# A change to a kernel

A Trainium2 kernel in Tile. Each change is traced through the code before it is run; then its result is given, and at the end why.

## The inputs

From the reference program:

~~~python
D_MODEL = 1024
BATCH = 1
SEQ = 2048
DEPTH = 1
GLA_HEADS = 4
GLA_VAL_WIDTH = D_MODEL // 2
GLA_DV = GLA_VAL_WIDTH // GLA_HEADS
GLA_DK = GLA_DV // 2
GLA_KEY_WIDTH = GLA_HEADS * GLA_DK
GLA_GATE_RANK = 16
GLA_TAU = 16.0
GLA_CHUNK = 64
ATT_WIDTH = D_MODEL - GLA_VAL_WIDTH
ATT_HEAD_DIM = 64
ATT_HEADS = ATT_WIDTH // ATT_HEAD_DIM
ROT_DIM = ATT_HEAD_DIM // 4
ROPE_THETA = 500000.0
DILATED_PATTERNS = ((128, 1), (512, 4), (2048, 16))
MIX_WIDTH = GLA_VAL_WIDTH + ATT_WIDTH
IN_WIDTH = 2 * GLA_KEY_WIDTH + 2 * GLA_VAL_WIDTH + 2 * GLA_GATE_RANK + 3 * ATT_WIDTH
MOE_GROUPS = 4
MOE_EXPERTS_PER_GROUP = 8
MOE_N_EXPERTS = MOE_GROUPS * MOE_EXPERTS_PER_GROUP
MOE_TOP_K = 2
MOE_D_FF = D_MODEL // 2
MOE_BLOCK = 128
EPS = 1e-6
NEG_INF = -1e30
kernel_name = 'hybrid_gla_dilated_attn_hier_moe'
_drawn_inputs = setup_inputs
def setup_inputs(seed: int = 0) -> dict:
    key = jax.random.key(seed)
    ks = jax.random.split(key, 18)
    def nrm(k, shape, scale):
        return jax.random.normal(k, shape, jnp.float32) * scale
    return {
        'x': nrm(ks[0], (BATCH, SEQ, D_MODEL), 1.0),
        'norm1_w': 1.0 + nrm(ks[1], (DEPTH, D_MODEL), 0.02),
        'w_in': nrm(ks[2], (DEPTH, D_MODEL, IN_WIDTH), D_MODEL ** -0.5),
        'gla_fwd_gate_w': nrm(ks[3], (DEPTH, GLA_GATE_RANK, GLA_KEY_WIDTH), GLA_GATE_RANK ** -0.5),
        'gla_fwd_gate_b': nrm(ks[4], (DEPTH, GLA_KEY_WIDTH), 0.1),
        'gla_bwd_gate_w': nrm(ks[5], (DEPTH, GLA_GATE_RANK, GLA_KEY_WIDTH), GLA_GATE_RANK ** -0.5),
        'gla_bwd_gate_b': nrm(ks[6], (DEPTH, GLA_KEY_WIDTH), 0.1),
        'gla_norm_w': 1.0 + nrm(ks[7], (DEPTH, GLA_DV), 0.02),
        'w_out': nrm(ks[8], (DEPTH, MIX_WIDTH, D_MODEL), MIX_WIDTH ** -0.5),
        'norm2_w': 1.0 + nrm(ks[9], (DEPTH, D_MODEL), 0.02),
        'router_group_w': nrm(ks[10], (DEPTH, D_MODEL, MOE_GROUPS), D_MODEL ** -0.5),
        'router_group_b': nrm(ks[11], (DEPTH, MOE_GROUPS), 0.01),
        'router_expert_w': nrm(ks[12], (DEPTH, MOE_GROUPS, D_MODEL, MOE_EXPERTS_PER_GROUP), D_MODEL ** -0.5),
        'router_expert_b': nrm(ks[13], (DEPTH, MOE_GROUPS, MOE_EXPERTS_PER_GROUP), 0.01),
        'expert_w_gate': nrm(ks[14], (DEPTH, MOE_N_EXPERTS, D_MODEL, MOE_D_FF), D_MODEL ** -0.5),
        'expert_w_up': nrm(ks[15], (DEPTH, MOE_N_EXPERTS, D_MODEL, MOE_D_FF), D_MODEL ** -0.5),
        'expert_w_down': nrm(ks[16], (DEPTH, MOE_N_EXPERTS, MOE_D_FF, D_MODEL), MOE_D_FF ** -0.5),
        'final_norm_w': 1.0 + nrm(ks[17], (D_MODEL,), 0.02),
    }
def setup_inputs(seed=0):
    import zlib
    import numpy as np
    out = dict(_drawn_inputs(seed))
    spreads = {}
    factors = {'router_group_b': 4.781, 'router_expert_b': 3.526, 'final_norm_w': 2.877}
    for name, (base, spread) in spreads.items():
        noise = np.random.default_rng([zlib.crc32(name.encode()), seed]).standard_normal(out[name].shape)
        drawn = base * np.exp(spread * noise) if base else spread * noise
        out[name] = __import__('jax').numpy.asarray(drawn.astype(out[name].dtype))
    for name, factor in factors.items():
        out[name] = (out[name] * factor).astype(out[name].dtype)
    return out
~~~

## The kernel

This version passes the check below. Parts that the changes do not touch are left out, as marked.

~~~python
import math
from contextlib import ExitStack
from itertools import zip_longest
import numpy as np
import concourse.bass as bass
import concourse.tile as tile
from concourse import mybir
from concourse.bass import ds
from concourse.masks import make_identity
from concourse._compat import with_exitstack
F32 = mybir.dt.float32
F32R = mybir.dt.float32r
BF16 = mybir.dt.bfloat16
I32 = mybir.dt.int32
# ... lines 15 to 17 left out
ALU = mybir.AluOpType
AX = mybir.AxisListType
PSUM = bass.MemoryType.PSUM
DRAM = bass.MemoryType.DRAM
P = 128
S = 2048
D = 1024
KD = D // P
NQ = 4
TQ = S // NQ
EPS = 1e-6
NEG = -1e30
NE = 32
NWIDE = 16
# ... lines 32 to 38 stand in the diff
ATT_LAG = 4
LEAD = 3
NFIX = 1
CUTS = 2
FRONT = 4
YSB = 3
# ... lines 45 to 51 stand in the diff
EARLY_LOW = {1: 14, 2: 15, 3: 15}
NRAW, NSPL, CRAW = 8, 4, 6
PPB = 5
PSS, PSO, PSG = 4, 1, 2
C_GQ, C_GK, C_GV, C_GG, C_LR = 0, 256, 512, 1024, 1536
C_AQ, C_AK, C_AV = 1568, 2080, 2592
def f32(ap):
    return ap.bitcast(F32)
def host_constants():
    t = np.arange(S, dtype=np.float32)
    inv = np.float32(500000.0) ** (-(np.arange(0, 16, 2, dtype=np.float32) / np.float32(16)))
    ang = t[:, None] * inv.astype(np.float32)[None, :]
    cos, sin = np.cos(ang).T.astype(np.float32), np.sin(ang).T.astype(np.float32)
    one, zero = np.ones((48, S), np.float32), np.zeros((48, S), np.float32)
    ropec = np.tile(np.concatenate([cos, cos, one], 0), (2, 1))
# ... lines 67 to 75 left out
def tile_trunk(ctx, tc, x, norm1_w, w_in, gfw, gfb, gbw, gbb, gnw, w_out, norm2_w, rgw, rgb, rew, reb,
               ewg, ewu, ewd, fnw, ropec, ropes, amask, out):
    nc = tc.nc
    V, A, G, T, SY = nc.vector, nc.scalar, nc.gpsimd, nc.tensor, nc.sync
# ... lines 80 to 82 left out
    uS = [scratch("uhi", (NQ - 2, P, KD * TQ)), scratch("ulo", (NQ - 2, P, KD * TQ))]
    qS = scratch("q", (8, 130, S))
    khS, klS = scratch("khi", (8, 64, S)), scratch("klo", (8, 64, S))
    vS = scratch("v", (S, 512))
    gvS = scratch("gv", (S, 512))
    ggS = scratch("gg", (S, 512))
    gqS = scratch("gq", (256, S))
    gkS = scratch("gk", (256, S))
    lrS = scratch("lr", (96, S))
    lseS = scratch("lse", (3, 8, S))
    attS = scratch("att", (512, S))
    glaS = scratch("gla", (S, 512))
    hS = scratch("h", (S, D))
    uS2 = scratch("u2", (S, D))
    xS = scratch("xlist", (2, NE))
    cp = ctx.enter_context(tc.tile_pool(name="cp", bufs=1, reuse_waits="tile"))
    ident = cp.tile([P, P], F32, name="ident")
    make_identity(nc, ident)
    mhalf = cp.tile([P, 16], F32, name="mhalf")
    V.memset(mhalf, -0.5)
    xr = x[0]
    by_class = lambda t: t.rearrange("(l c) n -> c l n", c=16)
    def row_bcast(w, n):
        return bass.AP(tensor=w.tensor, offset=w.offset, ap=[[0, P], [1, n]])
# ... lines 107 to 111 left out
    def split(dst_hi, dst_lo, src, low=None):
        A.copy(dst_hi, src)
        (low or V).tensor_tensor(dst_lo, src, f32(dst_hi), op=ALU.subtract)
    def w_stat(pm, u, w, m0, m, cuts=1):
        ps = pm.tile([P, 512], F32, name="psm")
        (uh, ul), (wh, wl) = u, w
        for c in range(cuts):
            ts = slice(512 // cuts * c, 512 // cuts * (c + 1))
            for k in range(KD):
                T.matmul(ps[:m, ts], wh[:, k, m0:m0 + m], uh[:, k, ts], start=(k == 0), stop=False)
                T.matmul(ps[:m, ts], wh[:, k, m0:m0 + m], ul[:, k, ts], start=False, stop=False)
                T.matmul(ps[:m, ts], wl[:, k, m0:m0 + m], uh[:, k, ts], start=False, stop=(k == KD - 1))
        return ps
    def x_stat(pm, u, w, i, n):
        ps = pm.tile([P, 512], F32, name="psm")
        (uh, ul), (wh, wl) = u, w
        sl = slice(i * P, (i + 1) * P)
        for k in range(KD):
            T.matmul(ps[:, :n], uh[:, k, sl], wh[:, k, :n], start=(k == 0), stop=False)
            T.matmul(ps[:, :n], uh[:, k, sl], wl[:, k, :n], start=False, stop=False)
            T.matmul(ps[:, :n], ul[:, k, sl], wh[:, k, :n], start=False, stop=(k == KD - 1))
# ... lines 133 to 135 left out
    def block(p, b):
        if p == 2:
            return (lambda t: t[:, b::16]), (lambda t: duo(t, b)), am[:, 768:896], 0
        st, c, j, nj = (1, 0, b, 16) if p == 0 else (4, *divmod(b, 4), 4)
# ... lines 140 to 143 left out
    def joint_lse(half, pS, tiles):
        hs = slice(4 * half, 4 * half + 4)
# ... lines 146 to 149 left out
        V.tensor_tensor(V_l, V_l, mine(nm), op=ALU.subtract)
        ps = pS.tile([P, 512], F32, name="psS")
# ... lines 152 to 157 left out
        yield
# ... lines 159 to 164 left out
        yield
# ... lines 166 to 172 left out
        V.tensor_tensor(R, R, M[:, None, :].to_broadcast([64, 3, P]), op=ALU.subtract)
# ... lines 174 to 176 left out
        yield
        A.activation(Z, Z, AF.Ln)
        V.tensor_tensor(Z, Z, M, op=ALU.add)
# ... lines 180 to 183 left out
        yield
    with ExitStack() as ca:
# ... lines 186 to 189 left out
        def load_w(pool, c0, n, low=None):
            wh = pool.tile([P, KD, pool_w[pool]], F32R, name="wh")[:, :, :n]
            wl = pool.tile([P, KD, pool_w[pool]], F32R, name="wl")[:, :, :n]
# ... lines 193 to 197 left out
        with ExitStack() as c1:
# ... lines 199 to 204 left out
            U, XT, POW = {}, {}, {}
# ... lines 206 to 247 left out
                ct = [ev.tile([P, 512], F32, name=n) for n in ("cs", "sn")]
# ... lines 249 to 257 left out
            for i in range(4):
# ... lines 259 to 262 left out
                nxt = norm_tile(0, i + 1) if i < 3 else None
                turn_tile(0, i, xs)
                xs = nxt
            for q in range(NQ):
                cs, sn = rope_load(q)
# ... lines 268 to 334 left out
        with ExitStack() as c2:
            wp = c2.enter_context(tc.tile_pool(name="wp", bufs=2, reuse_waits="tile"))
# ... lines 337 to 399 left out
            def maxima(h):
                aq, kk = MX.pop(h)
                for p in range(3):
                    for b0 in range(0, 16, 2):
# ... lines 404 to 406 left out
                        for i in range(2):
                            qa, ka, _, _ = block(p, b0 + i)
# ... lines 409 to 414 left out
                        for i in range(2):
# ... lines 416 to 422 left out
                            V.tensor_tensor_reduce(st[:, :n], o, ma, scale=-0.125, scalar=3e38, op0=ALU.add, op1=ALU.min,
                                                   accum_out=nm[:, col:col + 1])
                            je = sp.tile([P, 256], BF16, name="je", bufs=2)
                            A.activation(je[:, :n], st[:, :n], AF.Exp, bias=nm[:, col:col + 1], scale=-1.0,
                                         accum_out=zt[:, col:col + 1])
# ... lines 428 to 444 left out
            nxt = load_w(wp, *jobs[0][1:3])
            for n, (q, c0, nc_, dst, d0) in enumerate(jobs):
# ... lines 447 to 455 left out
                if n + 1 < len(jobs):
                    nxt = load_w(wp, *jobs[n + 1][1:3])
# ... lines 458 to 472 left out
    with ExitStack() as cb:
# ... lines 474 to 510 left out
        ATT, VAL, OUTS = {}, {}, {}
# ... lines 512 to 521 left out
        def att_scores(h, p, blocks):
# ... lines 523 to 536 left out
            for e, b in enumerate(blocks):
                ks, qs, _, _ = block(p, b)
# ... lines 539 to 546 left out
        def att_values(h, p, blocks, pts):
# ... lines 548 to 555 left out
            for e, b in enumerate(blocks):
# ... lines 557 to 560 left out
                cs = lambda k: slice(None) if p == 0 else slice(b // 4, 4 * k, 4)
# ... lines 562 to 573 left out
        def att_out(h):
            po, _ = OUTS.pop(h)
# ... lines 576 to 643 left out
        def gla_prep(g):
# ... lines 645 to 648 left out
            for i4 in range(4):
                sl = quarters()[i4]
# ... lines 651 to 665 left out
        def gla_scan(g):
# ... lines 667 to 673 left out
            for n8 in range(0, 31, GC):
# ... lines 675 to 687 left out
                yield
            GD[g] = qd, ki, v, ss
        def gla_out(g):
            qd, ki, v, ss = GD.pop(g)
            cols = slice(128 * g, 128 * g + 128)
            def scores(i4):
                sc = psG.tile([P, 8, 64], F32, name="psg")
                for n in range(8):
                    nn = 8 * i4 + n
                    for r in (slice(0, 64), slice(64, 128)):
# ... lines 698 to 701 left out
            def values(i4, at):
# ... lines 703 to 713 left out
                A.copy(oe, po)
# ... lines 715 to 721 left out
            def gated(oe, sg):
                vr = gs.tile([P, 4], F32, name="vr")
                o2 = gs.tile([P, P], F32, name="o2", bufs=1)
                for i in range(4):
                    A.activation(o2, oe[:, i], AF.Square, accum_out=vr[:, i:i + 1])
                V.tensor_scalar(vr, vr, 1.0 / P, EPS, op0=ALU.mult, op1=ALU.add)
                G.tensor_tensor(vr, vr, mhalf[:, 0:4], op=ALU.pow)
# ... lines 729 to 733 left out
            yield
            done = None
            for i4 in range(4):
                sg = gate_load(i4)
                nxt = scores(i4 + 1) if i4 < 3 else None
                yield
                oe = values(i4, as_)
                as_ = nxt
                if done:
                    A.dma_start(*done)
                yield
# ... lines 745 to 747 left out
                yield
            A.dma_start(*done)
        def both(a, b):
            live = [a, b]
            while live:
                for x in list(live):
                    try:
                        next(x)
                        yield
                    except StopIteration:
                        live.remove(x)
        def gla_ready(g):
            if g < 4:
                if g:
                    yield from gla_decay(g, psG)
                yield from gla_prep(g)
        def all_gla():
# ... lines 765 to 767 left out
            for _ in range(GLA_WAIT):
                yield
            yield from gla_ready(0)
            for g in range(4):
                yield from gla_scan(g)
                if g < 3:
                    gla_load(g + 1)
                yield from both(gla_out(g), gla_ready(g + 1))
# ... lines 776 to 782 left out
        for n, _ in enumerate(attention()):
            if n in (2, 8, 14, 20):
                next(work3, None)
            cred += GLA_RATE
            while cred >= 1:
                next(work2, None)
                cred -= 1
        for _ in work2:
            pass
    cg.close()
    dp = ctx.enter_context(tc.tile_pool(name="dp", bufs=1, side="right", reuse_waits="tile"))
    iota32 = dp.tile([P, NE], F32, name="iota32")
    G.iota(iota32, pattern=[[1, NE]], base=0, channel_multiplier=0, allow_small_or_imprecise_dtypes=True)
    iotar = dp.tile([P, ROWS], F32, name="iotar")
    G.iota(iotar, pattern=[[1, ROWS]], base=0, channel_multiplier=0, allow_small_or_imprecise_dtypes=True)
    tok1 = dp.tile([P, 16], F32, name="tok1")
    G.iota(tok1, pattern=[[P, 16]], base=1, channel_multiplier=1, allow_small_or_imprecise_dtypes=True)
    eid = dp.tile([P, 32], F32, name="eid")
    pos = dp.tile([P, 32], F32, name="pos")
    cw = dp.tile([P, 32], F32, name="cw")
    cnt = dp.tile([P, NE], F32, name="cnt")
    key = dp.tile([P, NE], F32, name="key")
    order = dp.tile([1, NE], U32, name="order")
    idx = dp.tile([P, NE + NGRP], I32, name="idx")
    ids = dp.tile([P, NE], I32, name="ids")
    wtab = dp.tile([P, NE], F32, name="wtab")
    idso = dp.tile([CAPX, NWIDE], I32, name="idso")
# ... lines 810 to 816 stand in the diff
    seq = [0] + narrow[:FRONT]
    del narrow[:FRONT]
    close = [w for w in reversed(wide[:-1]) if (w + 1) % 4][:len(wide) - len(narrow)]
    for w in wide:
        seq.append(w)
        if w not in close:
            seq.append(narrow.pop(0))
    seq += range(NE - NLAST, NE)
    todo = []
    for n, r in enumerate(seq):
        todo += [("up", r, 0), ("up", r, 1)]
        if n:
            todo += [("dn", seq[n - 1], 0), ("dn", seq[n - 1], 1)]
        todo += [("up", r, 2), ("up", r, 3)]
    todo += [("dn", seq[-1], 0), ("dn", seq[-1], 1)]
    rw = ctx.enter_context(tc.tile_pool(name="rw", bufs=1, side="right", reuse_waits="tile"))
    RAW, CH, DL, regs, used = {}, {}, {}, {}, set()
    spool = {}
    def raw_slot(n, dt=F32):
        return (rw if n < CRAW else spool["wk"]).tile([P, 4, 512], dt, name=f"raw{n}")
    def split_slots(n):
        return [(spool["wk"] if n else rw).tile([P, 4, 512], F32R, name=f"{w}{n}") for w in ("whi", "wlo")]
    def raw_load(i):
        kind, r, c = todo[i]
        if r >= NFIX and r not in regs:
            regs[r] = SY.value_load(order[0:1, r:r + 1], min_val=0, max_val=NE - 1)
        part = lambda w: w[0][ds(regs[r], 1) if r >= NFIX else slice(r, r + 1)].rearrange("o (c k p) f -> p (o c) k f", p=P, k=2)[:, c]
        raw = RAW[i] = raw_slot(i % NRAW)
        if kind == "up":
            one = SY.dma_start(raw[:, 0:2], part(ewg))
            DL[i] = SY.dma_start(raw[:, 2:4], part(ewu)).ins
        else:
            one = SY.dma_start(raw.rearrange("p (k n) f -> p k (n f)", k=2), part(ewd))
            DL[i] = one.ins
        if i >= NRAW:
            tc.add_manual_dep(one.ins, DL[i - (LQ if i > NRAW + LEAD or i < NRAW + 2 else LQ0)].name, mybir.DependencyInfo(mybir.DependencyClass.Sync, mybir.DependencyReason.DATA))
    def done(i):
        used.add(i)
        while len(RAW) < len(todo) and len(RAW) - NRAW in used:
            raw_load(len(RAW))
    def parts(i, high, low=None):
        raw = RAW[i]
        hi, lo = split_slots(i % NSPL)
        (A.copy if high is A else high.tensor_copy)(hi, raw)
        CH[todo[i]] = hi, lo, [f32(hi), f32(lo)] if todo[i][1] == seq[0] else [raw]
        def lower():
            low.tensor_tensor(lo, raw, f32(hi), op=ALU.subtract)
            if todo[i][1] >= NWIDE or todo[i][1] == seq[0]:
                done(i)
        return lower
    with ExitStack() as cc:
        wo = cc.enter_context(tc.tile_pool(name="wo", bufs=1, reuse_waits="tile"))
        mp = cc.enter_context(tc.tile_pool(name="mp", bufs=2, reuse_waits="tile"))
        rs_ = cc.enter_context(tc.tile_pool(name="rs", bufs=2, reuse_waits="tile"))
        pco = cc.enter_context(tc.tile_pool(name="pco", bufs=4, space=PSUM, reuse_waits="tile"))
        pct = cc.enter_context(tc.tile_pool(name="pct", bufs=2, space=PSUM, reuse_waits="tile"))
        pcr = cc.enter_context(tc.tile_pool(name="pcr", bufs=2, space=PSUM, reuse_waits="tile"))
        n2b = wo.tile([P, D], F32, name="n2b")
        A.dma_start(n2b, row_bcast(norm2_w, D))
        wr = wo.tile([P, KD, 64], F32, name="wr")
# ... lines 877 to 883 left out
        A.dma_start(rb[:, 0:4], row_bcast(rgb, 4))
        A.dma_start(rb[:, 4:36], row_bcast(reb, 32))
        upper = wo.tile([P, P], BF16, name="upper")
        V.memset(upper, 1.0)
        G.affine_select(out=upper, in_=upper, pattern=[[1, P]], compare_op=ALU.is_gt, fill=0.0, base=0,
                        channel_multiplier=-1)
# ... lines 890 to 895 left out
        eint = wo.tile([P, 1], I32, name="eint")
        G.iota(eint, pattern=[[0, 1]], base=0, channel_multiplier=1)
        kint = wo.tile([P, 1], I32, name="kint")
        V.tensor_scalar(kint, eint, 5, 1, op0=ALU.arith_shift_right, op1=ALU.bitwise_and)
        V.tensor_scalar(eint, eint, 31, None, op0=ALU.bitwise_and)
# ... lines 901 to 905 left out
        V.tensor_scalar(first, ecol, float(NFIX), 2e6, op0=ALU.is_lt, op1=ALU.mult)
        V.tensor_tensor(first, first, ecol, op=ALU.subtract)
# ... lines 908 to 916 left out
        C = {}
        def mix_load(i):
            t0 = i * P
            at = mp.tile([P, 4, P], F32, name="at")
            gl = mp.tile([P, 512], F32, name="gl")
            SY.dma_start(gl, by_class(glaS)[i])
            (SY if i > 1 else A).dma_start(at, attS[:, t0:t0 + P].rearrange("(j p) t -> p j t", p=P))
            xt = mp.tile([P, D], F32, name="xt2")
            C["x"] = SY.dma_start(xt, by_class(xr)[i]).ins
            mh = mp.tile([P, KD, P], F32R, name="mh")
            ml = mp.tile([P, KD, P], F32R, name="ml")
# ... lines 928 to 933 left out
        def mix_out(i):
            t0 = i * P
            xt, mh, ml = C.pop(i)
            po = [pco.tile([P, 512], F32, name="po") for _ in range(2)]
            for k in range(KD):
# ... lines 939 to 942 left out
                for n in range(2):
                    T.matmul(po[n], ml[:, k], WO[k][:, 0, 512 * n:512 * n + 512], start=False, stop=(k == KD - 1))
            h = mp.tile([P, D], F32, name="h", bufs=1)
            for n in range(2):
                V.tensor_tensor(h[:, 512 * n:512 * n + 512], po[n], xt[:, 512 * n:512 * n + 512], op=ALU.add)
            SY.dma_start(hS[t0:t0 + P, :], h)
            u2 = mp.tile([P, D], F32, name="u2")
            junk = mp.tile([P, D], BF16, name="junk", bufs=1)
            sq = rs_.tile([P, 1], F32, name="sq", bufs=4)
            for n in range(2):
                sl = slice(512 * n, 512 * n + 512)
                V.tensor_tensor(u2[:, sl], h[:, sl], n2b[:, sl], op=ALU.mult)
            A.activation(junk, h, AF.Square, accum_out=sq)
            V.tensor_scalar(sq, sq, 1.0 / D, EPS, op0=ALU.mult, op1=ALU.add)
            C["pow", i] = G.tensor_tensor(sq, sq, mhalf[:, 0:1], op=ALU.pow).ins
            C[i] = u2, sq
        def route_in(i):
            u2, sq = C.pop(i)
            uT = mp.tile([P, KD, P], F32, name="uT", bufs=1)
            for hf in range(2):
# ... lines 963 to 966 left out
                (A.copy if hf else V.tensor_copy)(uT[:, 4 * hf:4 * hf + 4], ps)
            A.activation(u2, u2, AF.Copy, scale=sq)
            SY.dma_start(uS2[i * P:i * P + P, :], u2)
            C[i] = uT, sq
        def route(i):
            uT, sq = C.pop(i)
            pr = pcr.tile([P, 512], F32, name="pr")
            for k in range(KD):
                T.matmul(pr[64 * (k % 2):64 * (k % 2) + 64, P:2 * P], wr[:, k], uT[:, k], start=(k < 2), stop=(k >= KD - 2),
                         skip_group_check=True)
            lt = rs_.tile([P, P], F32, name="lt")
            A.copy(lt, pr[:, P:2 * P])
            T.matmul(pr[:, 0:36], lt, pick, start=True, stop=True, skip_group_check=True)
            V.scalar_tensor_tensor(lg[:, i, 0:4], pr[:, 0:4], sq, rb[:, 0:4], op0=ALU.mult, op1=ALU.add)
            V.scalar_tensor_tensor(lg[:, i, 8:40], pr[:, 4:36], sq, rb[:, 4:36], op0=ALU.mult, op1=ALU.add)
# ... lines 982 to 1001 left out
            A.activation(ge, lg[:, i, 0:4], AF.Exp, bias=ngm, accum_out=gz)
            td = rs_.tile([P, 1], F32, name="td")
            V.tensor_tensor(td, tmx[:, i, 1:2], tmx[:, i, 0:1], op=ALU.subtract)
            C["exp", i] = A.activation(td, td, AF.Exp).ins
# ... lines 1006 to 1009 left out
            for kk in range(2):
                a_ = 2 * i + kk
                V.tensor_scalar(oh[:, a_], iota32, tf[:, kk:kk + 1], None, op0=ALU.is_equal)
                V.tensor_tensor(ohsum[:, a_ + 1], ohsum[:, a_], oh[:, a_], op=ALU.add)
                V.tensor_scalar(va[:, kk, 0], iota32, tf[:, kk:kk + 1], tok1[:, i:i + 1], op0=ALU.is_equal, op1=ALU.mult)
                V.tensor_scalar(va[:, kk, 1], iota32, tf[:, kk:kk + 1], cw[:, a_:a_ + 1], op0=ALU.is_equal, op1=ALU.mult)
            C[i] = va
        def place(i):
            pk = pcr.tile([P, 512], F32, name="pr")
            ohr = rs_.tile([P, 2, ROWS], F32, name="ohr")
            two = slice(2 * i, 2 * i + 2)
            T.matmul(pk[:, 0:64], ones, ohsum[:, two].rearrange("p a e -> p (a e)"), start=True, stop=False)
            T.matmul(pk[:, 0:64], upper, oh[:, two].rearrange("p a e -> p (a e)"), start=False, stop=True)
            for kk in range(2):
                a_ = 2 * i + kk
                jk = rs_.tile([P, NE], F32, name="jk")
                V.scalar_tensor_tensor(jk, pk[:, 32 * kk:32 * kk + 32], 1.0, oh[:, a_], op0=ALU.mult, op1=ALU.mult,
                                       accum_out=pos[:, a_:a_ + 1])
                V.tensor_scalar(ohr[:, kk], iotar, pos[:, a_:a_ + 1], None, op0=ALU.is_equal)
            C[i] = C[i], ohr
        def tabulate(i):
            va, ohr = C.pop(i)
# ... lines 1032 to 1036 left out
        def ranks():
# ... lines 1038 to 1042 left out
            V.scalar_tensor_tensor(kcol, pc[:, 32:33], 32.0, ecol, op0=ALU.mult, op1=ALU.subtract)
            V.scalar_tensor_tensor(key, pc[:, 0:NE], 32.0, iota32, op0=ALU.mult, op1=ALU.subtract)
# ... lines 1045 to 1047 left out
            A.copy(cnt, pc[:, 0:NE])
            jr = rs_.tile([P, NE], F32, name="jr")
            rcol = rs_.tile([P, 1], F32, name="rcol")
            V.scalar_tensor_tensor(jr, key, kcol, onef, op0=ALU.is_gt, op1=ALU.mult, accum_out=rcol)
            for e in range(2):
                V.tensor_scalar(perm[e], iota32, rcol, kind[:, e:e + 1], op0=ALU.is_equal, op1=ALU.mult)
# ... lines 1054 to 1070 left out
        pi = pcr.tile([P, 512], F32, name="pr")
        pw = pct.tile([P, 4, P], F32, name="pst2").rearrange("p a n -> p (a n)")
        for e, ps in ((0, pi), (1, pw)):
            T.matmul(ps[:, 0:NE], tabs[:, 0:P], perm[e], start=True, stop=True)
            T.matmul(ps[0:CAPX, NE:NE + NWIDE], tabs[:, P:ROWS], perm[e][:, 0:NWIDE], start=True, stop=True)
        V.tensor_scalar(idx[:, 0:NE], pi[:, 0:NE], -1.0, 0.0, op0=ALU.add, op1=ALU.max)
        io = rs_.tile([CAPX, NWIDE], F32, name="io")
        V.tensor_scalar(io, pi[0:CAPX, NE:NE + NWIDE], -1.0, 0.0, op0=ALU.add, op1=ALU.max)
        for e in range(P // CAPX):
            V.tensor_copy(idx[CAPX * e:CAPX * e + CAPX, NE:NE + NGRP],
                          io.rearrange("p (g e) -> p e g", e=P // CAPX)[:, e])
        def past(dst, src, base):
            none = rs_.tile([P, NE], F32, name="none")
            none = none[0:dst.shape[0], 0:dst.shape[1]]
            V.tensor_scalar(none, src, 0.0, float(NOROW), op0=ALU.is_equal, op1=ALU.mult)
            V.tensor_tensor(dst, none, base, op=ALU.add)
        past(ids, pi[:, 0:NE], idx[:, 0:NE])
# ... lines 1088 to 1095 stand in the diff
        wk = ce.enter_context(tc.tile_pool(name="wk", bufs=1, reuse_waits="tile"))
        spool["wk"] = wk
        xq = ce.enter_context(tc.tile_pool(name="xq", bufs=2, reuse_waits="tile"))
        hq = ce.enter_context(tc.tile_pool(name="hq", bufs=2, reuse_waits="tile"))
        pg = ce.enter_context(tc.tile_pool(name="pg", bufs=6, space=PSUM, reuse_waits="tile"))
        po_ = ce.enter_context(tc.tile_pool(name="po_", bufs=1, space=PSUM, reuse_waits="tile"))
        ptp = ce.enter_context(tc.tile_pool(name="ptp", bufs=1, space=PSUM, reuse_waits="tile"))
        XT, XW, XG, UP, HM, HW, DN = {}, {}, {}, {}, {}, {}, {}
        EW = P // CAPX
        def gather(r):
            XG[r] = xq.tile([P, D], F32, name="xg")
            G.indirect_dma_start(out=XG[r], out_offset=None, in_=uS2[:],
                                 in_offset=bass.IndirectOffsetOnAxis(ap=idx[:, r:r + 1], axis=0))
            if r < NWIDE and r % EW == 0:
                b = NE + r // EW
                XG[b] = xq.tile([P, D], F32, name="xg2", bufs=1)
                G.indirect_dma_start(out=XG[b], out_offset=None, in_=uS2[:],
                                     in_offset=bass.IndirectOffsetOnAxis(ap=idx[:, b:b + 1], axis=0))
        def turn(b, hf):
            xg = XG[b]
            ps = ptp.tile([P, 4, P], F32, name="pse")
            for j in range(4):
                T.transpose(ps[:, j, :], xg[:, (4 * hf + j) * P:(4 * hf + j + 1) * P], ident)
            return ps
        def feed(r, hf):
            if hf == 0:
                XT[r] = [xq.tile([P, KD, P], F32R, name=n) for n in ("xh", "xl")]
            sl = slice(4 * hf, 4 * hf + 4)
            xh, xl = XT[r]
            split(xh[:, sl], xl[:, sl], turn(r, hf))
        def feed_side(r, hf):
# ... lines 1127 to 1129 left out
            if hf == 0:
                XW[b] = xq.tile([P, KD, P], F32, name="xw", bufs=1)
            A.copy(XW[b][:, 4 * hf:4 * hf + 4], turn(b, hf))
# ... lines 1133 to 1139 left out
        def up(r, c):
            xh, xl = XT[r]
            if c == 0:
                UP[r] = [pg.tile([P, 512], F32, name="pg") for _ in range(2)]
                UP[r].append(po_.tile([P, 512], F32, name="po") if r < NWIDE else None)
            pgt = UP[r]
            hi, lo, raw = CH.pop(("up", r, c))
            for n in range(2):
                for kk in range(2):
                    k = 2 * c + kk
                    T.matmul(pgt[n], xh[:, k], hi[:, 2 * n + kk], start=(k == 0), stop=False)
                    T.matmul(pgt[n], xl[:, k], hi[:, 2 * n + kk], start=False, stop=False)
                    T.matmul(pgt[n], xh[:, k], lo[:, 2 * n + kk], start=False, stop=(k == KD - 1))
            if pgt[2] is not None:
                xw = XW[NE + r // EW]
                rows = slice(CAPX * (r % EW), CAPX * (r % EW) + CAPX)
                side(pgt[2], lambda kk: xw[:, 2 * c + kk, rows], raw, lambda n, kk: 2 * n + kk, c == 0, c == 3)
                if r != seq[0]:
                    done(todo.index(("up", r, c)))
        yw4 = hq.tile([P, D], F32, name="yw", bufs=1)
        def hidden(r):
            del XT[r]
            g_, u_, o_ = UP.pop(r)
            hm = hq.tile([P, 512], F32, name="hm")
# ... lines 1164 to 1166 left out
            if o_ is not None:
                tg = hq.tile([CAPX, 2, 512], F32, name="tg", bufs=1)
                for n in range(2):
                    A.copy(tg[:, n], o_[CAPX * (2 * n + 1):CAPX * (2 * n + 2)])
                for n in range(2):
                    V.tensor_tensor(tg[:, n], o_[CAPX * 2 * n:CAPX * (2 * n + 1)], tg[:, n], op=ALU.add)
                HW[r] = tg
        def hidden_side(r):
            if r not in HW:
                return
            tg = HW[r]
            hw = tg[:, 0]
            A.activation(hw, hw, AF.Silu)
            V.scalar_tensor_tensor(hw, tg[:, 1], wto[:, r:r + 1], hw, op0=ALU.mult, op1=ALU.mult)
            HW[r] = hw
        def down_in(r):
            hm = HM.pop(r)
            hh = hq.tile([P, 4, P], F32R, name="hh")
            hl = hq.tile([P, 4, P], F32R, name="hl")
# ... lines 1186 to 1190 left out
        def down_in_side(r):
            hw = HW.pop(r, None)
            if hw is None:
                return
            ww = hq.tile([P, 4, CAPX], F32, name="hwT", bufs=1)
# ... lines 1196 to 1198 left out
            A.copy(ww, ps)
            DN[r][2] = ww
        def down(r, c, beside=False):
            hh, hl, ww, yp = DN[r]
            if c == 0:
                yp += [pg.tile([P, 512], F32, name="pg") for _ in range(2)]
                if ww is not None:
                    yp.append(pg.tile([P, 512], F32, name="pg") if beside else po_.tile([P, 512], F32, name="po"))
            hi, lo, raw = CH.pop(("dn", r, c))
            for n in range(2):
                for kk in range(2):
                    k = 2 * c + kk
                    T.matmul(yp[n], hh[:, k], hi[:, 2 * kk + n], start=(k == 0), stop=False)
                    T.matmul(yp[n], hl[:, k], hi[:, 2 * kk + n], start=False, stop=False)
                    T.matmul(yp[n], hh[:, k], lo[:, 2 * kk + n], start=False, stop=(k == 3))
            if ww is not None:
                side(yp[2], lambda kk: ww[:, 2 * c + kk], raw, lambda n, kk: 2 * kk + n, c == 0, c == 1)
                if r != seq[0]:
                    done(todo.index(("dn", r, c)))
# ... lines 1218 to 1235 stand in the diff
                return
            z = CAPX * (r % EW)
            yw = yw4[z:z + CAPX]
            for n in range(2):
                A.copy(yw[:, 512 * n:512 * n + 512], yp[2][CAPX * (2 * n + 1):CAPX * (2 * n + 2)])
            for n in range(2):
                cs = slice(512 * n, 512 * n + 512)
                V.tensor_tensor(yw[:, cs], yp[2][CAPX * 2 * n:CAPX * (2 * n + 1)], yw[:, cs], op=ALU.add)
            G.indirect_dma_start(out=hS[:], out_offset=out_rows(idso[:, r:r + 1]), in_=yw, in_offset=None,
                                 bounds_check=S - 1, oob_is_err=False, compute_op=ALU.add)
        def overflow():
            HB = NE // 2
            big = hq.tile([P, HB, NE], F32, name="big", bufs=1)
            t = {n: hq.tile([P, NE], F32, name="x" + n, bufs=1) for n in ("rk", "cap", "n", "in", "out", "ex", "ps")}
            def table(dst, inner, outer, op, scale=None):
                for hf in range(2):
                    js = slice(HB * hf, HB * hf + HB)
                    wide = lambda a: a[:, None, :].to_broadcast([P, HB, NE])
                    V.tensor_tensor(big, wide(inner), outer[:, js, None].to_broadcast([P, HB, NE]), op=op)
                    if scale is not None:
                        V.tensor_tensor(big, big, wide(scale), op=ALU.mult)
                    V.tensor_reduce(dst[:, js], big, axis=AX.X, op=ALU.add)
                    yield
            yield from table(t["rk"], key, key, ALU.is_gt)
            V.tensor_scalar(t["cap"], t["rk"], float(NWIDE), float(CAPX), op0=ALU.is_lt, op1=ALU.mult)
            V.tensor_scalar(t["cap"], t["cap"], float(P), None, op0=ALU.add)
            V.tensor_tensor(t["n"], cnt, t["cap"], op=ALU.subtract)
            V.tensor_scalar(t["n"], t["n"], 0.0, 127.0, op0=ALU.max, op1=ALU.add)
            yield
            xi = hq.tile([P, NE], I32, name="xi", bufs=1)
            V.tensor_copy(xi, t["n"])
            V.tensor_scalar(xi, xi, 7, None, op0=ALU.arith_shift_right)
            V.tensor_copy(t["n"], xi)
            yield
# ... lines 1270 to 1273 left out
            V.tensor_tensor(t["out"], t["in"], t["n"], op=ALU.subtract)
            yield
            yield from table(t["ex"], t["in"], iota32, ALU.is_le)
            V.tensor_scalar(xexp, t["ex"][0:1], float(NE - 1), None, op0=ALU.min)
            V.scalar_tensor_tensor(t["cap"], t["out"], -128.0, t["cap"], op0=ALU.mult, op1=ALU.add)
            yield
            yield from table(t["ps"], iota32, t["ex"], ALU.is_equal, t["cap"])
            V.scalar_tensor_tensor(t["ps"], iota32, 128.0, t["ps"], op0=ALU.mult, op1=ALU.add)
            G.dma_start(xS[0:1], t["ex"][0:1])
            G.dma_start(xS[1:2], t["ps"][0:1])
        for n in range(CRAW, NRAW):
# ... lines 1285 to 1289 left out
        for n, t in EARLY_LOW.items():
            with tc.issue_after(C["pow", t]):
                low[n]()
        gather(seq[0])
        with tc.issue_after(routed):
            feed(seq[0], 0)
            feed(seq[0], 1)
            feed_side(seq[0], 0)
            feed_side(seq[0], 1)
        gather(seq[1])
        nxt = iter([2 * len(todo)] + list(range(LEAD + 1, 2 * len(todo))))
        def ahead(step):
            n = next(nxt)
# ... lines 1303 to 1313 stand in the diff
                if p is not None:
                    hidden_side(p)
                if r is not None:
                    up(r, 0)
# ... lines 1318 to 1323 stand in the diff
                low()
                if p is not None:
                    down_in_side(p)
                    low = ahead(2)
                    feed_side(q, 0)
                    down(p, 0, beside)
                    low()
                    low = ahead(3)
                    feed_side(q, 1)
                    down(p, 1)
                    low()
                    down_out(p)
                if n + 1 < NE:
                    feed(seq[n + 1], 0)
                    if n + 2 < NE:
                        gather(seq[n + 2])
                low = ahead(4)
# ... lines 1341 to 1346 stand in the diff
                    feed(seq[n + 1], 1)
                low = ahead(5)
# ... lines 1349 to 1394 stand in the diff
        nx = nc.values_load(xnum[0:1, 0:1], min_val=0, max_val=NE)
        with tc.For_i(0, nx, 1) as j:
            reg = SY.value_load(xexp[0:1, ds(j, 1)], min_val=0, max_val=NE - 1)
            xb = xq.tile([P, 2], F32, name="xb")
            for n in range(2):
                one_ = xS[n:n + 1, ds(j, 1)]
                SY.dma_start(xb[:, n:n + 1], bass.AP(tensor=one_.tensor, offset=one_.offset, ap=[[0, P], [1, 1]]))
            rel = xq.tile([P, 32], F32, name="rel")
            far = xq.tile([P, 32], F32, name="far")
            V.tensor_scalar(rel, pos, xb[:, 1:2], float(NOROW), op0=ALU.subtract, op1=ALU.add)
            V.tensor_scalar(far, eid, xb[:, 0:1], None, op0=ALU.is_equal)
            V.tensor_tensor(rel, rel, far, op=ALU.mult)
            V.tensor_scalar(rel, rel, -float(NOROW), None, op0=ALU.add)
            tw = xq.tile([P, 32, 2], F32, name="tw")
# ... lines 1409 to 1411 left out
            for a_ in range(32):
                oh = xq.tile([P, P], F32, name="oh", bufs=2)
                V.tensor_scalar(oh, iotar[:, 0:P], rel[:, a_:a_ + 1], None, op0=ALU.is_equal)
                T.matmul(pp_, oh, tw[:, a_], start=(a_ == 0), stop=(a_ == 31))
            wt = xq.tile([P, 1], F32, name="wt")
            V.tensor_copy(wt, pp_[:, 1:2])
            ix0 = xq.tile([P, 1], I32, name="ix0")
            V.tensor_scalar(ix0, pp_[:, 0:1], -1.0, 0.0, op0=ALU.add, op1=ALU.max)
            ixf = xq.tile([P, 1], F32, name="ixf")
            V.tensor_scalar(ixf, pp_[:, 0:1], 0.0, float(NOROW), op0=ALU.is_equal, op1=ALU.mult)
            ix = xq.tile([P, 1], I32, name="ix")
            V.tensor_tensor(ix, ixf, ix0, op=ALU.add)
            xg = xq.tile([P, D], F32, name="xg")
            G.indirect_dma_start(out=xg, out_offset=None, in_=uS2[:],
                                 in_offset=bass.IndirectOffsetOnAxis(ap=ix0[:, 0:1], axis=0))
            xT = xq.tile([P, KD, P], F32, name="xT")
            for hf in range(2):
                ps = px.tile([P, 4, P], F32, name="ps1")
                for jj in range(4):
                    T.transpose(ps[:, jj, :], xg[:, (4 * hf + jj) * P:(4 * hf + jj + 1) * P], ident)
                V.tensor_copy(xT[:, 4 * hf:4 * hf + 4], ps)
            gu = []
            for n, src in enumerate((ewg, ewu)):
                w = xq.tile([P, KD, 512], F32, name=f"w{n}")
                SY.dma_start(w, src[0][ds(reg, 1)].rearrange("o (k p) f -> p (o k) f", p=P))
                ps = px.tile([P, 512], F32, name=f"psg{n}", bufs=1)
                for k in range(KD):
                    T.matmul(ps, xT[:, k], w[:, k], start=(k == 0), stop=(k == KD - 1))
                gu.append(ps)
            hm = xq.tile([P, 512], F32, name="hm")
            A.activation(hm, gu[0], AF.Silu)
            V.tensor_tensor(hm, hm, gu[1], op=ALU.mult)
            hT = xq.tile([P, 4, P], F32, name="hT")
            ps = px.tile([P, 4, P], F32, name="ps1")
            for jj in range(4):
                T.transpose(ps[:, jj, :], hm[:, jj * P:(jj + 1) * P], ident)
            V.tensor_copy(hT, ps)
            w = xq.tile([P, 4, D], F32, name="wd")
            SY.dma_start(w, ewd[0][ds(reg, 1)].rearrange("o (k p) f -> p (o k) f", p=P))
            ysb = xq.tile([P, D], F32, name="ysb")
            for n in range(2):
                yp = px.tile([P, 512], F32, name="psy")
                for k in range(4):
                    T.matmul(yp, hT[:, k], w[:, k, 512 * n:512 * n + 512], start=(k == 0), stop=(k == 3))
                V.tensor_scalar(ysb[:, 512 * n:512 * n + 512], yp, wt[:, 0:1], None, op0=ALU.mult)
            G.indirect_dma_start(out=hS[:], out_offset=bass.IndirectOffsetOnAxis(ap=ix[:, 0:1], axis=0), in_=ysb,
                                 in_offset=None, bounds_check=S - 1, oob_is_err=False, compute_op=ALU.add)
    again = nc.values_load(xany[0:1, 0:1], min_val=0, max_val=1)
# ... lines 1460 to 1471 stand in the diff
                t0 = i * P
                h = fp.tile([P, D], F32, name="fh")
                (SY if i % 2 else A).dma_start(h, hS[t0:t0 + P, :])
                o = fp.tile([P, D], F32, name="fo")
                sq = fp.tile([P, 1], F32, name="fsq")
                A.activation(o, h, AF.Square, accum_out=sq)
                V.tensor_scalar(sq, sq, 1.0 / D, EPS, op0=ALU.mult, op1=ALU.add)
                G.tensor_tensor(sq, sq, mhalf[:, 0:1], op=ALU.pow)
                V.scalar_tensor_tensor(o, h, sq, fb, op0=ALU.mult, op1=ALU.mult)
                G.dma_start(by_class(out[0])[i], o)
_INS = ["x", "norm1_w", "w_in", "gla_fwd_gate_w", "gla_fwd_gate_b", "gla_bwd_gate_w", "gla_bwd_gate_b", "gla_norm_w",
        "w_out", "norm2_w", "router_group_w", "router_group_b", "router_expert_w", "router_expert_b",
        "expert_w_gate", "expert_w_up", "expert_w_down", "final_norm_w"]
def kernel(**inputs):
# ... lines 1486 to 1490 left out
    for name, a in given:
        a = np.ascontiguousarray(a)
        arrays[f"in_{name}_dram"] = a
        args.append(nc.dram_tensor(f"in_{name}_dram", a.shape, mybir.dt.from_np(a.dtype), kind="ExternalInput").ap())
    args.append(nc.dram_tensor("out_0_dram", (1, S, D), F32, kind="ExternalOutput").ap())
# ... lines 1496 to 1499 left out
~~~

## The check

Each version is built for the chip and then run in the instruction-level simulator with its race detector on. The run must end, and the outputs must be finite and agree with the reference within bounds. A version can fail by a data race, a semaphore race, a deadlock, NaN or inf, wrong values, a read of memory that it has not written, or a refusal by the build. The simulator fills memory that was never written with NaN and refuses most reads of bytes that still belong to an earlier tile. Tile gives a tile its slot at its first write; tiles of one tag take their slots in the order in which the code first writes them, while other ready work may be reordered; a deadlock over slots is found when the kernel is built.

## Change 1, to the kernel above

~~~diff
--- before.py
+++ after.py
@@ -32,7 +32,7 @@
 CAPX = 32
 NGRP = NWIDE * CAPX // P
 ROWS = P + CAPX
-NLAST = 2
+NLAST = 3
 NOROW = 1 << 20
 GLA_RATE = 0.9
 GLA_WAIT = 6
@@ -45,7 +45,6 @@
 LQ, LQ0 = 4, 2
 POOLS = 42
 MAN = {mybir.EngineType.PE, mybir.EngineType.Activation, mybir.EngineType.DVE}
-FDVE = (1, 3, 6, 8, 11, 13, 15)
 WRB = 3
 PRE_AT = 8
 EARLY = {1: 13, 2: 13, 3: 15}
@@ -810,7 +809,7 @@
     wto = dp.tile([CAPX, NWIDE], F32, name="wto")
     xnum = dp.tile([1, 1], I32, name="xnum")
     xany = dp.tile([1, 1], I32, name="xany")
-    tokl = dp.tile([P, NLAST, 2], F32, name="tokl")
+    idl = dp.tile([P, 2, NLAST], I32, name="idl")
     xexp = dp.tile([1, NE], I32, name="xexp")
     narrow = list(range(NWIDE, NE - NLAST))
     wide = list(range(1, NWIDE))
@@ -1088,8 +1087,10 @@
         past(idso, pi[0:CAPX, NE:NE + NWIDE], io)
         V.tensor_copy(wtab, pw[:, 0:NE])
         routed = V.tensor_copy(wto, pw[0:CAPX, NE:NE + NWIDE]).ins
-        for e in range(2):
-            V.tensor_scalar(tokl[:, :, e], pi[:, NE - NLAST:NE], -1.0 - e * D, None, op0=ALU.add)
+        lastids = ids[:, NE - NLAST:NE]
+        V.tensor_scalar(idl[:, 0], lastids, 127, 4, op0=ALU.bitwise_and, op1=ALU.logical_shift_left)
+        V.tensor_scalar(idl[:, 1], lastids, 7, None, op0=ALU.arith_shift_right)
+        V.tensor_tensor(idl[:, 0], idl[:, 0], idl[:, 1], op=ALU.add)
     cw_.close()
     YL = {}
     with ExitStack() as ce:
@@ -1218,18 +1219,19 @@
         out_rows = lambda t: bass.IndirectOffsetOnAxis(ap=t, axis=0)
         def down_out(r):
             yp = DN[r][3]
-            if r >= NE - NLAST:
-                y = raw_slot(r % 2, F32R)
-                for n in range(2):
-                    A.copy(y[:, n], yp[n])
-                    V.tensor_tensor(y[:, 2 + n], yp[n], f32(y[:, n]), op=ALU.subtract)
-                YL[r] = y
+            if r == NE - 1:
+                YL[r] = yp
                 return
             ysb = hq.tile([P, D], F32, name="ysb", bufs=YSB)
             for n in range(2):
                 A.copy(ysb[:, 512 * n:512 * n + 512], yp[n])
-            G.indirect_dma_start(out=hS[:], out_offset=out_rows(ids[:, r:r + 1]), in_=ysb, in_offset=None,
-                                 bounds_check=S - 1, oob_is_err=False, compute_op=ALU.add)
+            def add():
+                G.indirect_dma_start(out=hS[:], out_offset=out_rows(ids[:, r:r + 1]), in_=ysb, in_offset=None,
+                                     bounds_check=S - 1, oob_is_err=False, compute_op=ALU.add)
+            if r == NE - NLAST:
+                HELD.append(add)
+            else:
+                add()
         def down_out_side(r):
             _, _, ww, yp = DN.pop(r)
             if ww is None:
@@ -1303,11 +1305,65 @@
             if n < len(todo):
                 return parts(n, A, G if POOLS >> step & 1 else V)
             return lambda: None
+        HP, STORES, HELD = [], [], []
+        def final_load():
+            fb = xq.tile([P, D], F32, name="xg2", bufs=1)
+            SY.dma_start(fb, row_bcast(fnw, D))
+            for i in range(16):
+                if i < 2:
+                    h = (xq.tile([P, KD, P], F32, name="xw", bufs=1).rearrange("p k t -> p (k t)"), hq.tile([P, D], F32, name="yw", bufs=1))[i]
+                elif i % 2 == 0:
+                    t = raw_slot(i // 2).rearrange("p (a k) f -> p a (k f)", a=2)
+                    h = t[:, 0]
+                else:
+                    h = t[:, 1]
+                SY.dma_start(h, hS[P * i:P * i + P, :])
+                HP.append(h)
+            return fb
+        def normed(h, fb):
+            junk = hq.tile([P, D], BF16, name="big", bufs=1)
+            sq = hq.tile([P, 1], F32, name="fsq", bufs=4)
+            A.activation(junk, h, AF.Square, accum_out=sq)
+            V.tensor_scalar(sq, sq, 1.0 / D, EPS, op0=ALU.mult, op1=ALU.add)
+            G.tensor_tensor(sq, sq, mhalf[:, 0:1], op=ALU.pow)
+            return lambda: V.scalar_tensor_tensor(h, h, sq, fb, op0=ALU.mult, op1=ALU.mult)
+        def final_rows(fb):
+            late = None
+            for i in range(17):
+                nxt = normed(HP[i], fb) if i < 16 else None
+                if late:
+                    late()
+                    STORES.append(SY.dma_start(by_class(out[0])[i - 1], HP[i - 1]).ins)
+                late = nxt
+                yield
+        def last_gather():
+            for z in range(NLAST):
+                t = (xq.tile([P, D], F32, name="xg"), xq.tile([P, D], F32, name="xg"), hq.tile([P, D], F32, name="tg", bufs=1))[z] if False else \
+                    (hq.tile([P, D], F32, name="tg", bufs=1) if z == 2 else xq.tile([P, D], F32, name="xg"))
+                r = NE - NLAST + z
+                G.indirect_dma_start(out=t, out_offset=None, in_=hS[:],
+                                     in_offset=bass.IndirectOffsetOnAxis(ap=idx[:, r:r + 1], axis=0))
+                XL.append(t)
+        XL = []
+        def last_rows(z, fb):
+            t = XL[z]
+            normed(t, fb)()
+            after = STORES if z == 0 else STORES[-1:]
+            one = G.indirect_dma_start(out=out[0], out_offset=bass.IndirectOffsetOnAxis(ap=idl[:, 0, z:z + 1], axis=0), in_=t,
+                                       in_offset=None, bounds_check=S - 1, oob_is_err=False).ins
+            for x in after:
+                tc.add_manual_dep(one, x.name, mybir.DependencyInfo(mybir.DependencyClass.Sync, mybir.DependencyReason.DATA))
+            STORES.append(one)
         spread = overflow()
         with tc.manual_schedule(engines=MAN):
             for n in range(NE + 1):
                 r, p, q = (seq[m] if 0 <= m < NE else None for m in (n, n - 1, n + 1))
                 beside = p is not None and r is not None and max(p, r) < NWIDE
+                if n == NE - 1:
+                    assert len(RAW) == len(todo)
+                    fb = final_load()
+                    final = final_rows(fb)
+                    HELD.pop()()
                 if p is not None:
                     hidden(p)
                 low = ahead(0)
@@ -1318,6 +1374,9 @@
                 if p is not None:
                     down_in(p)
                 low()
+                if n == NE:
+                    for _ in range(4):
+                        next(final, None)
                 low = ahead(1)
                 if r is not None:
                     up(r, 1)
@@ -1341,6 +1400,9 @@
                 if r is not None:
                     up(r, 2)
                 low()
+                if n == NE - 1:
+                    for _ in range(2):
+                        next(final, None)
                 if p is not None:
                     down_out_side(p)
                 if n + 1 < NE:
@@ -1349,46 +1411,26 @@
                 if r is not None:
                     up(r, 3)
                 low()
+                if n == NE - 1:
+                    for _ in range(2):
+                        next(final, None)
                 if n:
                     next(spread, None)
+                if n == NE - 1:
+                    last_gather()
             for _ in spread:
                 pass
-        fb = xq.tile([P, D], F32, name="xg2", bufs=1)
-        SY.dma_start(fb, row_bcast(fnw, D))
-        HP = []
-        rest = [raw_slot(n) for n in range(2, NRAW)] + [f32(t) for t in split_slots(0)]
-        for j, t in enumerate(rest):
-            t = t.rearrange("p (a k) f -> p a (k f)", a=2)
-            SY.dma_start(t, hS[2 * P * j:2 * P * j + 2 * P, :].rearrange("(a p) n -> p a n", p=P))
-            HP += [t[:, 0], t[:, 1]]
-        iotaf = xq.tile([P, D], F32, name="xg")
-        G.iota(iotaf, pattern=[[1, D]], base=0, channel_multiplier=0, allow_small_or_imprecise_dtypes=True)
-        OH = {}
-        for z in range(NLAST):
+            for _ in final:
+                pass
+            y = raw_slot(0)
             for e in range(2):
-                OH[z, e] = xq.tile([P, D], F32R, name=("xh", "xl")[e])
-                V.tensor_scalar(OH[z, e], iotaf, tokl[:, z, e:e + 1], None, op0=ALU.is_equal)
-        for i in range(16):
-            h = HP[i]
-            e, c = divmod(i, 8)
-            for n in range(2):
-                sl = slice(512 * n, 512 * n + 512)
-                ps = pg.tile([P, 512], F32, name="pg")
-                terms = [(OH[z, e][:, c * P:c * P + P], YL[NE - NLAST + z][:, 2 * w + n]) for z in range(NLAST) for w in range(2)]
-                for q, (o, y) in enumerate(terms):
-                    T.matmul(ps, o, y, start=(q == 0), stop=(q == len(terms) - 1))
-                V.tensor_tensor(h[:, sl], ps, h[:, sl], op=ALU.add)
-            junk = hq.tile([P, D], F32, name="ysb", bufs=YSB)
-            sq = hq.tile([P, 1], F32, name="fsq", bufs=4)
-            A.activation(junk, h, AF.Square, accum_out=sq)
-            V.tensor_scalar(sq, sq, 1.0 / D, EPS, op0=ALU.mult, op1=ALU.add)
-            G.tensor_tensor(sq, sq, mhalf[:, 0:1], op=ALU.pow)
-            if i in FDVE:
-                V.scalar_tensor_tensor(h, h, sq, fb, op0=ALU.mult, op1=ALU.mult)
-            else:
-                A.activation(h, h, AF.Copy, scale=sq)
-                G.tensor_tensor(h, h, fb, op=ALU.mult)
-            SY.dma_start(by_class(out[0])[i], h)
+                cs = slice(512 * e, 512 * e + 512)
+                V.tensor_tensor(XL[2][:, cs], YL[NE - 1][e], XL[2][:, cs], op=ALU.add)
+            for e in range(2):
+                A.copy(y[:, e], YL[NE - 1][e])
+            YL[NE - 1] = y
+            for z in range(NLAST):
+                last_rows(z, fb)
     with ExitStack() as cx:
         xq = cx.enter_context(tc.tile_pool(name="xx", bufs=1, reuse_waits="tile"))
         px = cx.enter_context(tc.tile_pool(name="px", bufs=2, space=PSUM, reuse_waits="tile"))
@@ -1460,12 +1502,9 @@
     with ExitStack() as cf:
         fp = cf.enter_context(tc.tile_pool(name="fp", bufs=6, reuse_waits="tile"))
         with tc.For_i(0, again, 1) as _:
-            for z in range(NLAST):
-                for w in range(2):
-                    r = NE - NLAST + z
-                    G.indirect_dma_start(out=hS[:], out_offset=bass.IndirectOffsetOnAxis(ap=ids[:, r:r + 1], axis=0),
-                                         in_=f32(YL[r][:, 2 * w:2 * w + 2]).rearrange("p k f -> p (k f)"), in_offset=None,
-                                         bounds_check=S - 1, oob_is_err=False, compute_op=ALU.add)
+            G.indirect_dma_start(out=hS[:], out_offset=bass.IndirectOffsetOnAxis(ap=ids[:, NE - 1:NE], axis=0),
+                                 in_=YL[NE - 1][:, 0:2].rearrange("p k f -> p (k f)"), in_offset=None,
+                                 bounds_check=S - 1, oob_is_err=False, compute_op=ALU.add)
             fb = fp.tile([P, D], F32, name="fb", bufs=1)
             SY.dma_start(fb, row_bcast(fnw, D))
             for i in range(16):
~~~

### Trace

**Step 1. Hunks.**
- `NLAST` goes 2 to 3, which moves `narrow`, `seq` and `todo`. `FDVE` is removed.
- `tokl` becomes `idl`, int32 [P,2,3], in `dp`.
- `idl` is computed from `ids[:, 29:32]` by and/shift/add on VectorE.
- `down_out`: rank 31 keeps its PSUM pair in `YL`; rank 29's scatter-add is put into `HELD`; the others add at once.
- New helpers: `final_load` (tags `xg2`, `xw`, `yw`, `raw1..raw7`), `normed` (`big`, `fsq`), `final_rows`, `last_gather` (`xg` twice, `tg`), `last_rows` (scatter into `out[0]`).
- The loop calls them at n=31 and n=32, except `last_rows` and the remaining steps of `final_rows`, which run after it. The one-hot matmul tail is gone.
- The `again` loop adds only `YL[31]`.

**Step 2. Does `seq` still come out at 32 entries?** `narrow` is 16..28 (13) and `wide` is 1..15 (15). After FRONT, `seq` is 0,16,17,18,19 and `narrow` holds 9. `close` takes 15-9=6 of the reversed list: 14,13,12,10,9,8. The other 9 wides each pop one narrow, which empties the list exactly. 5+24+3=32. Expert 15 is seq[27], then 28,29,30,31.

**Step 3. `assert len(RAW) == len(todo)` at n=31.** `todo` has 192 entries. Calls of `ahead` at n=0 are four (none,4,5,6); each later n makes six. Before n=31 parts 0..186 exist. Chunk 191 needs 183 in `used`; 183 belongs to narrow rank 30 and its `lower` has run. The earlier wide chunks were marked in `up`/`down` by n=28, rank 0's in `lower`. The assertion holds.

**Step 4. `idl` arithmetic.** hS row t is class t>>7, position t&127; `by_class` puts it at token (t&127)*16+(t>>7). The three instructions give exactly that. t=0 gives 0, t=129 gives 17, t=2047 gives 127*16+15=2047. An empty row holds 1<<20: and gives 0, shift gives 8192, past `bounds_check=S - 1`, so it is dropped. The bit operations are on int32, and the add is below 2^24, where the Trainium skill's VectorE page says integers are exact. `ids` is written by `past(ids, ...)` just before.

**Step 5. Are the recycled slots free?** `xw` was last read by `side` for rank 15 at n=27. `yw4` was last used in `down_out_side(15)` at n=28. `xg2` and `tg` are also done by then. `xg` for seq[31] was gathered at n=29 and turned at n=30. `tg` was [CAPX,2,512] fp32, 4096 bytes per partition; [P,D] fp32 is the same. `big` was 16*32*4=2048 bytes; bf16 [P,D] is 2048. There is no growth. `big` also needs the `spread` generator to be past its last table; the printed yields number about ten and there are thirty calls before `final` starts. Lines 1270 to 1273 are unseen, but four lines are unlikely to exceed the remainder.

**Step 6. Raw slots taken early.** At n=31 chunks 184..191 lie in raw0..raw7. `final_load` writes new tiles raw1..raw7, while old raw3..raw7 (187..191) are read by `parts` only later in the code. Is there a cycle? The release of an old tile waits for all its accessors, the later ones too. The new loads are on SY, which is not in `MAN`, so they can be placed after the reads. `parts(187..191)` run at `ahead(0)..ahead(4)` of n=31 and need no new load. The first `next(final)` comes after `ahead(4)`, and its four rows use `xw`, `yw` and raw1, whose old chunk 185 was split at n=30. At n=32 rows 4..7 use raw2 and raw3. No edge returns.

**Step 7. HELD and GpSimd.** `HELD.pop()()` follows `final_load`, so rank 29's add must wait for all sixteen hS reads, the last of which waits for chunk 191. The lowers of 188 and 190 run on GpSimd (POOLS bits 1,3,5). If the add were ahead of them on that queue, it would block: load raw6 waits for the lower of 190. The Pool engine is not in `MAN`; the add is not ready before those loads are scheduled, so the lowers go first. `ysb` has three slots: 28, 29 (held) and 30; rank 30's copy needs the slot of seq[27], already added. No hold-up arises there.

**Step 8. Values in the last rows.** HP holds all contributions up to rank 28, wide sides included (rank 15's ends at n=28). Rows of ranks 29..31 are stale in it. `last_gather` follows adds 29 and 30, so XL has both. XL[2] additionally gets `YL[31]` by VectorE, one PSUM and one SBUF input, which is legal. A token in 29 and 31 appears in XL[0] without 31 and in XL[2] complete; the later scatter wins. A token in 30 and 31 behaves alike. Tokens in 29 and 30 are complete in both. The adds still take `ysb` unscaled, as in the narrow case before, so weighting does not change.

**Step 9. Order of writes to `out`.** z=0 gets a Sync dependency on all sixteen stores, because `for _ in final` has run the generator out (17 trips, store i-1 on trips 1..16). z=1 depends on z=0, z=2 on z=1. The argument order matches `raw_load`: waiter first, then the name waited on. These are semaphore waits, which the DMA page requires, since issue order does not order these writes. Indices inside one scatter are distinct apart from dropped ones.

**Step 10. `normed` and in-place stores.** Row i: Square on ScalarE, scale on VectorE, pow on GpSimd, then next row's Square and scale before the deferred multiply. At most two `fsq` are live of four. The multiply writes h before its store. `fb` is loaded first in `final_load`.

**Step 11. `YL` across scopes.** Down(31)'s two `pg` banks are read by VectorE, then copied by ScalarE to `raw_slot(0)`; the same-bank reads are serialized by the bank tracker. raw0 is below CRAW, so it lies in `rw`, alive for the `again` loop. `final_load` does not take raw0 (i//2 starts at 1). Columns 0:2 are written whole. hS lacks only rank 31 then, which the loop adds once.

**Step 12. Operand and name checks.** `last_gather`'s conditional never evaluates the `if False` branch. `HP`, `STORES`, `HELD`, `XL` are all bound before their first call. `out[0]` starts at offset 0 with shape [2048,1024], as an indirect destination like `hS[:]`. No use of `tokl` or `OH` is left in the printed lines.

**Step 13. Weighing.** No fault was followed to an end. The riskiest new access is the load into raw3..raw7 ahead in code of the old tiles' reads; it closes by the release on all accessors and by `MAN` leaving out SY and Pool. Second is the scatter over `out`, closed by `tc.add_manual_dep(one, x.name, ...)`. The forecast is a pass, with deadlock as the main remaining risk.

Verdict before the run: it passes the check (chance of passing: 73 in 100).

### Result

The version passed the check. It also gave the right result on a Trainium2 chip.

## Why change 1 passed

A near version deadlocked:

~~~text
DeadlockException: Deadlock detected!
Tile raw5_21295 (needed by I-21296, InstDMACopy from kernel.py::845) is waiting for a slot of tag 'raw5' (without tag= or offset=, a tile's tag is its name) of pool 'rw' (bufs=1); all of that tag's slots are held by raw5_21256.
If the tiles on a line above must be live at the same time, raise bufs= for their tag or give some of them another tag.
  line 1528, in kernel: with tile.TileContext(nc, schedule_with_timeline_sim=True) as tc:
~~~

From that version to this one:

~~~diff
--- before.py
+++ after.py
@@ -1226,6 +1226,11 @@
             for n in range(2):
                 A.copy(ysb[:, 512 * n:512 * n + 512], yp[n])
-            G.indirect_dma_start(out=hS[:], out_offset=out_rows(ids[:, r:r + 1]), in_=ysb, in_offset=None,
-                                 bounds_check=S - 1, oob_is_err=False, compute_op=ALU.add)
+            def add():
+                G.indirect_dma_start(out=hS[:], out_offset=out_rows(ids[:, r:r + 1]), in_=ysb, in_offset=None,
+                                     bounds_check=S - 1, oob_is_err=False, compute_op=ALU.add)
+            if r == NE - NLAST:
+                HELD.append(add)
+            else:
+                add()
         def down_out_side(r):
             _, _, ww, yp = DN.pop(r)
@@ -1301,5 +1306,5 @@
                 return parts(n, A, G if POOLS >> step & 1 else V)
             return lambda: None
-        HP, STORES = [], []
+        HP, STORES, HELD = [], [], []
         def final_load():
             fb = xq.tile([P, D], F32, name="xg2", bufs=1)
@@ -1355,4 +1360,9 @@
                 r, p, q = (seq[m] if 0 <= m < NE else None for m in (n, n - 1, n + 1))
                 beside = p is not None and r is not None and max(p, r) < NWIDE
+                if n == NE - 1:
+                    assert len(RAW) == len(todo)
+                    fb = final_load()
+                    final = final_rows(fb)
+                    HELD.pop()()
                 if p is not None:
                     hidden(p)
@@ -1407,11 +1417,8 @@
                 if n:
                     next(spread, None)
-                if n == NE - NLAST:
-                    for _ in spread:
-                        pass
-                    fb = final_load()
-                    final = final_rows(fb)
                 if n == NE - 1:
                     last_gather()
+            for _ in spread:
+                pass
             for _ in final:
                 pass
~~~

The easiest place to break is the handover of `raw1` to `raw7` from weight chunks to the output rows. Each tag has one slot, and tiles of a tag are first written in code order (the stated Tile rule). So `final_load` must come after the last `raw_load`.

This version calls it at `n == NE - 1`, behind `assert len(RAW) == len(todo)`. By then parts 0 to 186 are made, and all 192 chunks have been loaded. Of the parts still to come in the code, the new tiles wait only for `parts(187)` to `parts(191)`, and none of these needs an output row.

The near version called it at the end of `n == NE - NLAST`, that is n=29. Parts reached 180 there, so RAW reached 188; chunks 189, 190 and 191 (`raw5`, `raw6`, `raw7`) came later in the code. The message has one `raw5` tile waiting for another. Its line 845 is the `one = SY.dma_start(raw[:, 0:2], part(ewg))` of `raw_load`, and the only such load of `raw5` still to come is chunk 189, so it waits behind the tile of rows 10 and 11. Those rows are last used in `for _ in final`. On ScalarE, under `manual_schedule`, `parts(189)` at n=31 stands ahead of their Square, which closes the cycle.

`HELD` leaves rank 29's add behind the later loads, so the sixteen hS reads need not wait for it. Rank 29's rows in HP are stale, but `last_rows` overwrites them.

The trace in hindsight. The forecast was right. Step 3 (all chunks loaded, assertion holds) and step 6 (old chunks split before any output row is needed) decided it. The trace did not spell out that an earlier `final_load` would put its tiles ahead of chunks 189 to 191, but its counts give that. Step 5 rested on left-out lines for the length of `spread` ("unlikely to exceed the remainder"); the build shows no deadlock over `big`. Step 7's claim about Pool order is a scheduling argument; the result settles only that no deadlock arose. The correct outputs in the simulator and on the chip agree with steps 4, 8 and 9. The `again` path of step 11 is not shown to have executed: not run.

To carry over. When a tail reuses single-slot tags of a prefetch ring, count how far the ring has been loaded at the call: every remaining load of those tags must stand before the reuse in the code if its consumer is ordered ahead of the reuse's release.
